# A change to a kernel

A Trainium2 kernel in raw Bass. Each change is traced through the code before it is run; then its result is given, and at the end why.

## The inputs

From the reference program:

~~~python
D_MODEL = 1024
BATCH = 1
SEQ = 256
DEPTH = 1
DEC_BATCH = 8
DEC_SEQ = 4
PAST_LEN = 2048
PAGE_SIZE = 128
D_PLE = 256
MIX_A = D_MODEL // 2
MIX_B = D_MODEL - MIX_A
H_A = 4
DV_A = MIX_A // H_A
DK_A = DV_A // 2
H_B = 4
DV_B = MIX_B // H_B
DK_B = DV_B
N_EXPERTS = 32
TOP_K = 4
D_FF = D_MODEL
SWIGLU_LIMIT = 7.0
SWIGLU_ALPHA = 1.702
CHUNK = 64
EXPERT_BLOCK = 128
LN_EPS = 1e-5
NORM_EPS = 1e-6
LB_FLOOR = 1e-20
DEEPNORM_ALPHA = (2 * DEPTH) ** 0.25
DEEPNORM_BETA = (8 * DEPTH) ** -0.25
SPLIT_SIZES = (H_A * DK_A, H_A * DK_A, MIX_A, MIX_A, H_A, H_A, H_B * DK_B, H_B * DK_B, MIX_B, MIX_B)
N_IN = sum(SPLIT_SIZES)
SPLIT_POINTS = tuple(int(s) for s in np.cumsum(SPLIT_SIZES)[:-1])
kernel_name = 'mlstm_hgrn2_moe_deepnorm_step'
~~~

The reference program's inputs, by name, type and shape:

~~~text
x_prompt: float32 [1, 256, 1024]
x_sample: float32 [8, 4, 1024]
state_mlstm_C: float32 [1, 8, 4, 64, 128]
state_mlstm_n: float32 [1, 8, 4, 64]
state_mlstm_m: float32 [1, 8, 4]
state_hgrn_S: float32 [1, 8, 4, 128, 128]
p_prompt: float32 [1, 1, 256, 256]
p_sample: float32 [1, 8, 4, 256]
ln_in_g: float32 [1024]
ln_in_b: float32 [1024]
w_in: float32 [1, 1024, 3592]
mlstm_ig_bias: float32 [1, 4]
mlstm_fg_bias: float32 [1, 4]
mlstm_norm_g: float32 [1, 512]
hgrn_lb_logits: float32 [1, 512]
hgrn_norm_g: float32 [1, 512]
w_out: float32 [1, 1024, 1024]
ln1_g: float32 [1, 1024]
ln1_b: float32 [1, 1024]
w_router: float32 [1, 1024, 32]
b_router: float32 [1, 32]
w_gate: float32 [1, 32, 1024, 1024]
b_gate: float32 [1, 32, 1024]
w_up: float32 [1, 32, 1024, 1024]
b_up: float32 [1, 32, 1024]
w_down: float32 [1, 32, 1024, 1024]
b_down: float32 [1, 32, 1024]
w_ple_gate: float32 [1, 1024, 1024]
w_ple_proj: float32 [1, 256, 1024]
ln2_g: float32 [1, 1024]
ln2_b: float32 [1, 1024]
~~~

## The kernel

This version passes the check below. Parts that the changes do not touch are left out, as marked.

~~~python
from contextlib import ExitStack
import numpy as np
import concourse.bass as bass
from concourse import mybir
F32 = mybir.dt.float32
BF16 = mybir.dt.bfloat16
I32 = mybir.dt.int32
U32 = mybir.dt.uint32
U8 = mybir.dt.uint8
ALU = mybir.AluOpType
ACT = mybir.ActivationFunctionType
AX_X = mybir.AxisListType.X
P = 128
D = 1024
KT = D // P
NP, NSEQ, TS = 256, 8, 4
NS = NSEQ * TS
NT = NP + NS
TILES = [(0, P), (P, P), (NP, NS)]
H = 4
DKA, DV = 64, 128
NE, TOPK = 32, 4
DPLE = 256
BLK = 64
NPAIR = NE // 2
NXP = (NT * TOPK - 1) // BLK // 2 + 1
NEXTRA = 2 * NXP
NBLK = NE + NEXTRA
# ... lines 29 to 37 stand in the diff
RING = 12
W_GROUPS = [2056, 1544, 2568, 0, 512, 3080, 1024]
IF_COL = 1536
IN_SLOTS = 4 * len(W_GROUPS)
# ... lines 42 to 47 stand in the diff
    p = np.arange(P)[:, None]
    t = np.arange(P)[None, :]
    f = np.zeros((P, CF_W), np.float32)
# ... lines 51 to 60 left out
    for n, half in enumerate(LEVELS):
# ... lines 62 to 64 left out
class Steps:
    def __init__(self, eng, sem):
        self.eng, self.sem, self.n = eng, sem, 0
    def __call__(self, ins):
        self.n += 1
        ins.then_inc(self.sem, 1)
        self.eng.wait_ge(self.sem, self.n)
def trunk_step(nc, a, o):
# ... lines 73 to 81 left out
    with ExitStack() as ctx:
        place = {}
        free = [-(-nc.sbuf_base // 32) * 32]
        def sb(name, shape, dt=F32):
# ... lines 86 to 101 left out
        S = Semaphores()
# ... lines 103 to 106 left out
        xT = sb("xT", [P, KT, NT])
# ... lines 108 to 116 left out
        G = sb("G", [P, H, NT])
# ... lines 118 to 120 left out
        T = [sb("T0", [P, H, NT])]
        EM = sb("EM", [P, H, NT])
        T += [sb(f"T{n}", [P, H, NT]) for n in (1, 2, 3)]
        V = sb("V", [P, 3, D])
        AB, ABs = sb("AB", [P, H, 3, P]), sb("ABs", [NS, H, NS])
        AA, AAs = sb("AA", [P, H, 3, P]), sb("AAs", [NS, H, NS])
        S0 = sb("S0", [P, NSEQ, H, DV])
        C0 = sb("C0", [P, NSEQ, 2, DV])
# ... lines 129 to 160 left out
        sel = [sb(f"sel{n}", [3 * NE, 2, BLK], BF16) for n in range(2)]
# ... lines 162 to 168 left out
        VB = [view(b, 0, NSEQ * DV) for b in (T[1], T[2])]
        KBt = view(AB, 0, 3 * 512).rearrange("p (i n) -> p i n", i=3)
        KAt = view(AA, 0, 3 * 256).rearrange("p (i n) -> p i n", i=3)
        sp_s, cp_s, np_s = view(T[3], 0, 512), view(T[3], 512, 256), view(T[3], 768, 2 + 2 * NSEQ)
        p_in = view(T[1], 0, 3 * DPLE).rearrange("p (i d) -> p i d", i=3)
        pT = view(T[2], 0, 2 * NT).rearrange("p (k t) -> p k t", k=2)
        x1 = over("x1", [P, 3, D], "G", 0, "EM")
        xTe = [over("xTe0", [P, KT, 4 * BLK], "G", 12288, "EM"), over("xTe1", [P, KT, 4 * BLK], "V", 0, "V")]
        g_s = over("g_s", [P, D], "G", 20480, "EM")
        h_s = over("h_s", [P, D], "G", 24576, "EM")
        hTe = over("hTe", [P, KT, 2 * BLK], "G", 28672, "EM")
        y_s = over("y_s", [P, D], "G", 32768, "EM")
        GT = [over(f"GT{n}", [P, NT], "AB", 1152 * n, "AB") for n in range(3)]
        OH = over("OH", [P, 3, 4 * BLK], "AA", 3072, "AA")
        GW = over("GW", [P, 3, 2 * BLK], "AA", 0, "AA")
        ple_w = over("ple_w", [P, 10, P], "ln_g", 0, "ln_b")
        ple = over("ple", [P, NT], "ln_g", 5120, "ln_b")
        ps = ctx.enter_context(nc.psum_tensor("ps", [P, 8, 512], F32))
        ident = cf[:, CF_IDENT:CF_IDENT + P]
# ... lines 188 to 199 left out
        def num_s(g):
            return ps[:, 2 * g, NP:NP + 2 * NS].rearrange("p (b q t) -> p b q t", b=NSEQ, q=2)
# ... lines 202 to 213 left out
        def _(sp):
            used = [0]
            for i, (_, r) in enumerate(TILES):
                sp.dma_start(xs[0:r, i, :], x_src[i]).then_inc(S[f"x_in{i}"], 16)
                if i == 0:
# ... lines 219 to 228 stand in the diff
            for c0 in W_GROUPS:
                for q in range(4):
                    ring_load(w_in[:, 2 * q:2 * q + 2, c0:c0 + 512], True)
            for src in [w_out[k] for k in range(KT)]:
                ring_load(src, False)
            def ple_load(c):
                sp.wait_ge(S["ple_used"], c)
                if c == 0:
                    sp.wait_ge(S["x_norm"], 6)
                sp.dma_start(ple_w[:, 0:KT, :], w_pg[:, :, c * P:(c + 1) * P]).then_inc(S["ple_w_in"], 16)
                sp.dma_start(ple_w[:, KT:KT + 2, :], w_pp[:, :, c * P:(c + 1) * P]).then_inc(S["ple_w_in"], 16)
            for p in range(NPAIR):
                for w in range(3):
# ... lines 242 to 253 stand in the diff
            sp.wait_ge(S["pos_ok"], 1)
            extra = sp.value_load(n_exti[0:1, 0:1], min_val=0, max_val=NXP)
            with sp.If(extra > 0):
                with sp.Fori(0, NXP) as j:
                    with sp.If(extra > j):
                        e = [sp.value_load(blk_ei[0:1, bass.ds(j * 2 + (NE + q), 1)], min_val=0, max_val=NE - 1)
                             for q in range(2)]
                        extra_weights(j, e)
            for i, (_, r) in enumerate(TILES):
                sp.wait_ge(S["x_norm"], 7 + i)
                sp.dma_start(y_dst[i], xs[0:r, i, :]).then_inc(S["y_out"], 16)
            sp.wait_ge(S["y_out"], 48)
        @block.gpsimd
        def _(pool):
            with nc.allow_non_contiguous_dma(reason="small vectors laid out by partition"):
                for n, name in enumerate(("b_gate", "b_up", "b_down")):
                    pool.dma_start(view(T[n], 0, D)[0:NE, :], a[name][0]).then_inc(S["bias_in"], 16)
# ... lines 271 to 295 left out
            nc.gpsimd.tensor_tensor(S0[:, :, :, :], S0[:, :, :, :],
                                    decB[:, :, :].rearrange("p h b -> p b h").unsqueeze(3).to_broadcast([P, NSEQ, H, DV]),
                                    ALU.mult).then_inc(S["old_ok"], 1)
            dec_a = inter[:, :, NS:NS + NSEQ]
            nc.gpsimd.tensor_tensor(C0[:, :, :, :], C0[:, :, :, :],
                                    dec_a.rearrange("p g b -> p b g").unsqueeze(3).to_broadcast([P, NSEQ, 2, DV]),
                                    ALU.mult).then_inc(S["old_ok"], 1)
            nc.gpsimd.tensor_tensor(n0[:, :, :], n0[:, :, :], dec_a, ALU.mult).then_inc(S["old_ok"], 1)
            pool.wait_ge(S["mixed"], 2)
            for n in range(N_VB):
                if n >= len(VB):
                    pool.wait_ge(S["vb_used"], n - len(VB) + 1)
                off = 512 + n * DV if n < H else (n - H) * DV
                nc.gpsimd.tensor_tensor(VB[n % len(VB)][0:NS, :].rearrange("p (b v) -> p b v", b=NSEQ),
                                        V[0:NS, 2, off:off + DV].unsqueeze(1).to_broadcast([NS, NSEQ, DV]),
                                        seq_of.unsqueeze(2).to_broadcast([NS, NSEQ, DV]),
                                        ALU.mult).then_inc(S["vb_ok"], 1)
                if n == 1:
                    pool.wait_ge(S["st_ok"], 2)
                    with nc.allow_non_contiguous_dma(reason="small states laid out by partition"):
                        pool.dma_start(o[5][0, 0].rearrange("h d v -> d h v"),
                                       sp_s.rearrange("p (h v) -> p h v", h=H)).then_inc(S["st_out"], 16)
                        for h in range(H):
                            g, lo = h // 2, 64 * (h % 2)
                            pool.dma_start(o[2][0, 0, h], cp_s[lo:lo + 64, g * DV:(g + 1) * DV]).then_inc(S["st_out"], 16)
                            pool.dma_start(o[3][0, 0, h:h + 1].rearrange("o d -> d o"),
                                           np_s[lo:lo + 64, g:g + 1]).then_inc(S["st_out"], 16)
                            pool.dma_start(o[7][0, :, h].rearrange("b d -> d b"),
                                           np_s[lo:lo + 64, 2 + g * NSEQ:2 + (g + 1) * NSEQ]).then_inc(S["st_out"], 16)
# ... lines 325 to 331 stand in the diff
                    pool.dma_start(o[6][0, :, h].rearrange("b d v -> d b v"), C0[lo:lo + 64, :, g, :]).then_inc(S["st_out"], 16)
                pool.dma_start(o[4][0].rearrange("b h -> h b"), rows[:, 3, NP - 1:NP]).then_inc(S["st_out"], 16)
                pool.dma_start(o[8][0].rearrange("b h -> h b"), rows[:, 3, NP + TS - 1:NT:TS]).then_inc(S["st_out"], 16)
                pool.dma_start(o[9][0].rearrange("b h d v -> d (b h) v"),
                               S0[:, :, :, :].rearrange("p b h v -> p (b h) v")).then_inc(S["st_out"], 16)
            pool.wait_ge(S["ple_added"], KT)
# ... lines 338 to 341 left out
        def _(pe):
            mm = nc.tensor.matmul
            def slot_ready(n):
                pe.wait_ge(slot_full[n % RING], 16 * (n // RING + 1))
            pe.wait_ge(S["const_in"], 16)
            def transpose_x(i, first, bank0, x):
                r = TILES[i][1]
                for q in range(2):
# ... lines 350 to 352 left out
                    dst = ps[:, bank0 + q, 0:4 * r].rearrange("p (k t) -> p k t", k=4)
# ... lines 354 to 361 left out
            def project(c, group, j):
                bank = c % 3
# ... lines 364 to 385 left out
                    pe.sem_inc(S["slots_used"], 1)
# ... lines 387 to 451 left out
            for h in range(H):
                g, lo = h // 2, 64 * (h % 2)
# ... lines 454 to 462 left out
            for h in range(H):
                g, lo = h // 2, 64 * (h % 2)
# ... lines 465 to 518 left out
            for k in range(KT):
# ... lines 520 to 532 left out
                last.then_inc(S["slots_used"], 1)
            pe.wait_ge(S["kbt_ok"], 3)
            pe.wait_ge(S["old_ok"], 3)
            def state_done(last):
                last.then_inc(S["st_mm"], 1)
            def prompt_states():
                for h in range(H):
                    for i in range(2):
                        last = mm(ps[:, 5, h * DV:(h + 1) * DV], KBt[:, i, h * P:(h + 1) * P],
                                  V[:, i, 512 + h * DV:512 + (h + 1) * DV], start=i == 0, stop=i == 1)
                state_done(last)
                for h in range(H):
                    g, lo = h // 2, 64 * (h % 2)
                    for i in range(2):
                        mm(ps[lo:lo + 64, 6, g * DV:(g + 1) * DV], KAt[:, i, h * DKA:(h + 1) * DKA],
                           V[:, i, h * DV:(h + 1) * DV], start=i == 0, stop=i == 1)
                    for i in range(2):
                        mm(ps[lo:lo + 64, 6, 256 + g:257 + g], KAt[:, i, h * DKA:(h + 1) * DKA],
                           ones[:, 0:1], start=i == 0, stop=i == 1)
                mm(ps[:, 6, 320:320 + 2 * NSEQ], ident, n0[:, :, :].rearrange("p g b -> p (g b)"),
                   start=True, stop=False)
                for h in range(H):
                    g, lo = h // 2, 64 * (h % 2)
                    last = mm(ps[lo:lo + 64, 6, 320 + g * NSEQ:320 + (g + 1) * NSEQ],
# ... lines 557 to 583 stand in the diff
                if i == 0:
                    pe.wait_ge(S["router_in"], 32)
                if i == 2:
                    pe.wait_ge(S["logits_ok"], 1)
                for k in range(KT):
                    last = mm(ps[0:r, (4, 7, 4)[i], 0:NE], xT[:, k, t0:t0 + r], w_r[:, k, :],
                              start=k == 0, stop=k == KT - 1)
                last.then_inc(S["router_mm"], 1)
            def transpose_normed(i):
                pe.wait_ge(S["x_norm"], 4 + i)
                pe.wait_ge(S["r1_ok"], 6)
# ... lines 595 to 604 stand in the diff
            route(2)
            pe.wait_ge(S["pick_ok"], 3)
            for i, (_, r) in enumerate(TILES):
# ... lines 608 to 611 left out
            for j, (_, r) in enumerate(TILES):
                last = mm(ps[:, 4, P + 3 * NE:P + 4 * NE], ones[0:r, :], pick[0:r, j, :], start=j == 0, stop=j == 2)
            last.then_inc(S["rank_mm"], 1)
            def gather(buf, k0, nk, bank, c0, w):
                for k in range(k0, k0 + nk):
                    for i, (_, r) in enumerate(TILES):
                        last = mm(ps[:, bank, (k - k0) * w:(k - k0 + 1) * w], x1[0:r, i, k * P:(k + 1) * P],
                                  OH[0:r, i, c0:c0 + w], start=i == 0, stop=i == 2)
                last.then_inc(S["rows_mm"], 1)
            def gates_to_rows(bank):
                for i, (t0, r) in enumerate(TILES):
                    last = nc.tensor.transpose(ps[:, bank, t0:t0 + r], GW[0:r, i, :], ident[0:r, 0:r])
                last.then_inc(S["gt_mm"], 1)
            def combine_unit(n, gt):
                i, halves = (n // 2, (n % 2,)) if n < 4 else (2, (0, 1))
                t0, r = TILES[i]
                for half in halves:
                    lo = 64 * half if n == 4 else 0
# ... lines 630 to 648 stand in the diff
                for k in range(KT):
                    slots = [(PRE + first + 2 * k + q) % RING for q in range(2)]
                    for q, s in enumerate(slots):
                        pe.wait_ge(slot_full[s], p * (16 * PER // RING) + 16 * ((PRE + first + 2 * k + q) // RING + 1))
                    for half in range(2):
# ... lines 654 to 665 stand in the diff
                pe.wait_ge(S["h_ok"], p * 2 + (half + 1))
                for j in range(4):
                    c = (4 * half + j) * P
# ... lines 669 to 743 stand in the diff
                with pe.Fori(0, NXP) as j:
# ... lines 745 to 767 stand in the diff
            step = Steps(act, S["act_steps"])
            def f(out, in_, func, **kw):
                return nc.scalar.activation(out, in_, func, **kw)
# ... lines 771 to 775 left out
            def copy_xT(i, first, bank0):
                t0, r = TILES[i]
                for q in range(2):
                    act.wait_ge(S["xt_mm"], first + 2 * i + q + 1)
                    f(xT[:, 4 * q:4 * q + 4, t0:t0 + r], ps[:, bank0 + q, 0:4 * r].rearrange("p (k t) -> p k t", k=4),
                      ACT.Copy).then_inc(S["xT_ok"], 1)
# ... lines 782 to 787 left out
            def copy_values(base, off):
                for i, (_, r) in enumerate(TILES):
                    act.wait_ge(S["vt_mm"], base + i + 1)
                    f(V[0:r, i, off:off + 512], ps[0:r, 6 + (base + i) % 2, :], ACT.Copy).then_inc(S["v_ok"], 1)
# ... lines 792 to 799 left out
            for c, (buf, j) in enumerate(dest):
# ... lines 801 to 806 left out
                if buf is None:
                    step(f(rows[:, 0, :], ps[0:H, c % 3, 0:NT], ACT.Copy))
                    f(rows[:, 1, :], ps[32:32 + H, c % 3, 0:NT], ACT.Copy).then_inc(S["proj_ok"], 1)
# ... lines 810 to 845 left out
                if 22 <= c < 26:
                    act.wait_ge(S["rbc_mm"], c - 21)
                    f(EM[:, c - 22, :], ps[:, 7, 0:NT], ACT.Copy).then_inc(S["em_ok"], 1)
# ... lines 849 to 868 left out
            def inverse_rms(dst, bank0, done):
                sums = ps[:, bank0:bank0 + 3, :].rearrange("p b n -> p (b n)")[:, 0:H * NT]
                step(f(flat(dst), sums, ACT.Ln, scale=1.0 / DV, bias=eps[:, 1:2]))
                f(flat(dst), flat(dst), ACT.Exp, scale=-0.5).then_inc(done, 1)
# ... lines 873 to 882 left out
            for i, (_, r) in enumerate(TILES):
                f(KBt[0:r, i, :], ps[0:r, 5 + i, :], ACT.Copy).then_inc(S["kbt_ok"], 1)
            def state_out(n):
                act.wait_ge(S["st_mm"], n + 1)
                if n == 0:
                    f(sp_s, ps[:, 5, :], ACT.Copy).then_inc(S["st_ok"], 1)
                elif n == 1:
# ... lines 890 to 900 stand in the diff
                f(gate[0:r, i, :], top_v[0:r, i, 0:TOPK], ACT.Exp, bias=neg_v[0:r, i:i + 1],
                  accum_out=gsum[0:r, i:i + 1]).then_inc(S["gate_exp"], 1)
# ... lines 903 to 922 stand in the diff
            def swish(p):
                act.wait_ge(S["gl_ok"], p + 1)
                f(h_s[:, :], g_s[:, :], ACT.Sigmoid, scale=SWIGLU_ALPHA).then_inc(S["sg_ok"], 1)
            def copy_h(p):
                for half in range(2):
                    act.wait_ge(S["ht_mm"], p * 2 + (half + 1))
# ... lines 929 to 962 stand in the diff
                with act.Fori(0, NXP) as j:
# ... lines 964 to 970 stand in the diff
                        f(GT[0][:, :], ps[:, 7, 0:NT], ACT.Copy).then_inc(S["GT_ok"], 1)
                        swish(p)
                        copy_h(p)
# ... lines 974 to 977 left out
        def _(dve):
# ... lines 979 to 991 left out
            def norm_apply(i, n):
# ... lines 993 to 998 left out
                stt(out, x, mv[0:r, i, 3:4], ln_b[0:r, :], ALU.mult, ALU.add).then_inc(S["x_norm"], 1)
# ... lines 1000 to 1079 left out
            def mix(n):
# ... lines 1081 to 1087 left out
                if half <= 16:
                    def parts(b):
                        return flat(b).rearrange("p (b m) -> p b m", m=2 * half)
                    lo, hi = (slice(None), slice(None), slice(0, half)), (slice(None), slice(None), slice(half, 2 * half))
                else:
                    def parts(b):
                        return b[:, :, 0:NP].rearrange("p h (b m) -> p h b m", m=2 * half)
                    lo = (slice(None),) * 3 + (slice(0, half),)
# ... lines 1096 to 1238 left out
            for i, (_, r) in enumerate(TILES):
                src = ps[0:r, 5 + i // 2, (i % 2) * 256:(i % 2) * 256 + 256]
# ... lines 1241 to 1251 left out
            for i, (_, r) in enumerate(TILES):
                dve.wait_ge(S["router_mm"], i + 1)
                tt(logit[0:r, :], ps[0:r, (4, 7, 4)[i], 0:NE], br[0:r, :], ALU.add).then_inc(S["logits_ok"], 1)
# ... lines 1255 to 1261 left out
                nc.vector.tensor_reduce(pick[0:r, i, :], oneh[0:r, i, :, :].rearrange("p k e -> p e k"),
                                        axis=AX_X, op=ALU.add).then_inc(S["pick_ok"], 1)
# ... lines 1264 to 1267 left out
            def one_hot(g):
                tt(OH[:, :, :].rearrange("p i (e s) -> p i e s", e=4),
                   rows_iota.unsqueeze(1).unsqueeze(1).to_broadcast([P, 3, 4, BLK]),
                   row_of[:, :, 4 * g:4 * g + 4].unsqueeze(3).to_broadcast([P, 3, 4, BLK]), ALU.is_equal).then_inc(S["OH_ok"], 1)
            def gate_matrix(p):
                c0 = 2 * BLK * (p % 2)
                dve.wait_ge(S["OH_ok"], p // 2 + 1)
                tt(GW[:, :, :].rearrange("p i (e s) -> p i e s", e=2),
                   OH[:, :, c0:c0 + 2 * BLK].rearrange("p i (e s) -> p i e s", e=2),
                   gate_of[:, :, 2 * p:2 * p + 2].unsqueeze(3).to_broadcast([P, 3, 2, BLK]), ALU.mult).then_inc(S["GW_ok"], 1)
            def selector(p, buf):
                b = 2 * p
                tt(buf[:, :, :], cf[0:3 * NE, CF_PMOD:CF_PMOD + BLK].unsqueeze(1).to_broadcast([3 * NE, 2, BLK]),
                   blk_e[0:3 * NE, b:b + 2].unsqueeze(2).to_broadcast([3 * NE, 2, BLK]), ALU.is_equal).then_inc(S["sel_ok"], 1)
            def add_shares(p):
                for n in range(5):
# ... lines 1284 to 1286 left out
                    for half in halves:
                        lo = 64 * half if n == 4 else 0
                        x = xs[0:r, i, half * 512:(half + 1) * 512]
# ... lines 1290 to 1303 stand in the diff
                    stt(h_s[:, c], h_s[:, c], 1.0, g_s[:, c], ALU.add, ALU.mult).then_inc(S["h_ok"], 1)
            def ple_gated(c):
                dve.wait_ge(S["ple_sig"], c + 1)
                tt(ple[:, :], ple[:, :], ps[:, 7, 0:NT], ALU.mult).then_inc(S["ple_prod"], 1)
            def ple_add(c):
# ... lines 1309 to 1316 stand in the diff
            for i, (_, r) in enumerate(TILES):
                step(nc.vector.reciprocal(gsum[0:r, i:i + 1], gsum[0:r, i:i + 1]))
                step(ts(gate[0:r, i, :], gate[0:r, i, :], gsum[0:r, i:i + 1], None, ALU.mult))
            for i in range(3):
                sel4 = ext[:, 0:TOPK, :]
                step(tt(sel4, oneh[:, i, :, :], gate[:, i, :].unsqueeze(2).to_broadcast([P, TOPK, NE]), ALU.mult))
                step(nc.vector.tensor_reduce(gate_of[:, i, 0:NE], sel4.rearrange("p k e -> p e k"), axis=AX_X, op=ALU.add))
            gate_matrix(0)
            step(ts(ex[:, 0, :], ex[:, 3, :], float(CHUNKS[0]), None, ALU.is_gt))
            for c in CHUNKS[1:]:
                step(stt(ex[:, 0, :], ex[:, 3, :], float(c), ex[:, 0, :], ALU.is_gt, ALU.add))
            step(nc.vector.tensor_tensor_scan(ex[:, 1, :], ones[:, 0:NE], ex[:, 0, :], 0.0, ALU.mult, ALU.add))
            step(tt(ext[:, :, :], ex[:, 1, :].unsqueeze(1).to_broadcast([P, NEXTRA, NE]),
                    iota[:, 0:NEXTRA].unsqueeze(2).to_broadcast([P, NEXTRA, NE]), ALU.is_le))
            step(nc.vector.tensor_reduce(blk_e[:, NE:NBLK], ext[:, :, :], axis=AX_X, op=ALU.add))
# ... lines 1332 to 1335 left out
            step(tt(ext[:, 1, 0:NXP], ext[:, 0, 0:NXP], ex[:, 1, NE - 1:NE].to_broadcast([P, NXP]), ALU.is_lt))
            step(nc.vector.tensor_reduce(ext[:, 2, 0:1], ext[:, 1, 0:NXP], axis=AX_X, op=ALU.add))
            nc.vector.tensor_copy(n_exti[:, :], ext[:, 2, 0:1]).then_inc(S["pos_ok"], 1)
# ... lines 1339 to 1372 stand in the diff
                with dve.Fori(0, NXP) as j:
                    with dve.If(extra > j):
                        dve.wait_ge(S["cb_added"], j * 5 + 5 * NPAIR)
                        for q in range(2):
                            e = dve.value_load(blk_ci[0:1, bass.ds(j * 2 + (NE + q), 1)], min_val=0, max_val=NE)
                            ts(row_of[:, :, bass.ds(e, 1)], row_of[:, :, bass.ds(e, 1)], -float(BLK), None,
                               ALU.add).then_inc(S["row_moved"], 1)
# ... lines 1380 to 1387 left out
                            if q == 1:
                                last.then_inc(S["GW_ok"], 1)
                        dve.wait_ge(S["GW_ok"], j + (NPAIR + 1))
                        dve.sem_inc(S["OH_ok"], 1)
# ... lines 1392 to 1398 left out
            dve.wait_ge(S["cb_added"], extra * 5 + 5 * NPAIR)
# ... lines 1400 to 1426 left out
~~~

## The check

Each version is built for the chip and then run in the instruction-level simulator with its race detector on. The run must end, and the outputs must be finite and agree with the reference within bounds. A version can fail by a data race, a semaphore race, a deadlock, NaN or inf, wrong values, a read of memory that it has not written, or a refusal by the build. The simulator fills memory that was never written with NaN and refuses most reads of bytes that still belong to an earlier tile. The race detector takes semaphore waits and drains, with what follows from them, as order. Queue order serves between TensorE's matmuls and transposes, except in the row-tile case below; on another engine it does not order a compute instruction's write after an earlier compute instruction's read, whatever the distance. It also counts as data races, when nothing orders them, two engines on one PSUM bank and 32-partition quadrant, reads included; two matmuls from different row tiles of one tiling mode into one bank and quadrant; and two Pool instructions in which different Q7 cores both read or both write the same 16 partitions, the cores being counted from each operand's start partition. A wait on an engine's compute instruction covers its earlier compute instructions. Most reads of SBUF or PSUM bytes last written under another tensor's name are refused, padding included.

## Change 1, to the kernel above

~~~diff
--- before.py
+++ after.py
@@ -29,9 +29,9 @@
 CHUNKS = [BLK * c for c in range(1, -(-NT // BLK))]
 ALPHA = 2.0 ** 0.25
 LN_EPS, NORM_EPS, LB_FLOOR = 1e-5, 1e-6, 1e-20
-STATE_PAIRS = 4
-PLE_PAIR0 = 4
-CB_BANKS = (0, 1, 6, 7, 4)
+STATE_PAIR0, N_STATES = 1, 6
+PLE_PAIR0 = NPAIR - D // P
+CB_BANKS = (6, 7, 6, 7, 6)
 GATHERS = NPAIR - 2
 LIMIT, SWIGLU_ALPHA = 7.0, 1.702
 LEVELS = [1, 2, 4, 8, 16, 32, 64]
@@ -42,6 +42,7 @@
 OUT_SLOT0 = IN_SLOTS
 PRE = OUT_SLOT0 + KT
 PER = 6 * KT
+USED_PER = PER - 6
 CF_IDENT, CF_ONES, CF_TRI, CF_HEAD, CF_PMOD, CF_IOTA, CF_SEQ = 0, 128, 256, 384, 896, 1024, 1088
 CF_W = 1096
 def constant_arrays():
@@ -219,10 +220,20 @@
                     sp.dma_start(ln_g[:, :], a["ln_in_g"].partition_broadcast(P)).then_inc(S["ln1_in"], 16)
                     sp.dma_start(ln_b[:, :], a["ln_in_b"].partition_broadcast(P)).then_inc(S["ln1_in"], 16)
                     sp.dma_start(cf[:, :], a["const_f"]).then_inc(S["const_in"], 16)
+            def slot_free(m, j=None):
+                if m < PRE:
+                    return sp.wait_ge(S["slots_used"], m + 1)
+                p, t = divmod(m - PRE, PER)
+                w, k = t // (2 * KT), t % (2 * KT) // 2
+                if k == KT - 1:
+                    sem, n, per = S[("gate_mm", "up_mm", "y_mm")[w]], 4 * (p + 1), 4
+                else:
+                    sem, n, per = S["slots_used"], PRE + p * USED_PER + w * (2 * KT - 2) + t % (2 * KT) + 1, USED_PER
+                sp.wait_ge(sem, n if j is None else j * per + n)
             def ring_load(src, split):
                 n, s = used[0], used[0] % RING
                 if n >= RING:
-                    sp.wait_ge(S["slots_used"], n - RING + 1)
+                    slot_free(n - RING)
                 dst = ring[:, s, :].rearrange("p (k n) -> p k n", k=2) if split else ring[:, s, :]
                 sp.dma_start(dst, src).then_inc(slot_full[s], 16)
                 used[0] += 1
@@ -242,12 +253,12 @@
                     for k in range(KT):
                         for q in range(2):
                             ring_load(w_ex[w][2 * p + q, k], False)
-                        if w == 1 and k == KT - 2 and 0 <= p + 1 - PLE_PAIR0 < KT:
-                            ple_load(p + 1 - PLE_PAIR0)
+                        if w == 0 and k == KT - 2 and p >= PLE_PAIR0:
+                            ple_load(p - PLE_PAIR0)
             def extra_weights(j, e):
                 for n, (w, k, q) in enumerate((w, k, q) for w in range(3) for k in range(KT) for q in range(2)):
                     s = (PRE + n) % RING
-                    sp.wait_ge(S["slots_used"], j * PER + (PRE + NPAIR * PER + n - RING + 1))
+                    slot_free(PRE + NPAIR * PER + n - RING, j)
                     sp.dma_start(ring[:, s, :],
                                  w_ex[w][bass.ds(e[q], 1), k, :, :].rearrange("e p n -> p (e n)")
                                  ).then_inc(slot_full[s], 16)
@@ -325,7 +336,7 @@
             pool.wait_ge(S["vb_used"], N_VB)
             for i, (_, r) in enumerate(TILES):
                 pool.dma_start(p_in[0:r, i, :], p_src[i]).then_inc(S["p_in"], 16)
-            pool.wait_ge(S["st_ok"], 8)
+            pool.wait_ge(S["sample_added"], N_STATES)
             with nc.allow_non_contiguous_dma(reason="small states laid out by partition"):
                 for h in range(H):
                     g, lo = h // 2, 64 * (h % 2)
@@ -557,27 +568,19 @@
                               KAt[0:NS, 2, h * DKA:(h + 1) * DKA], seq_of, start=False, stop=h >= 2)
                 state_done(last)
             def sample_state(n):
-                b0 = (5, 0, 6, 6, 6, 6)[n]
-                b1 = b0 + 1
-                if n >= 2:
-                    pe.wait_ge(S["st_ok"], 2 + n - 1)
                 heads = [n] if n < H else [2 * (n - H), 2 * (n - H) + 1]
-                for q, bank in enumerate((b0, b1)):
-                    old = S0[:, 4 * q:4 * q + 4, n, :] if n < H else C0[:, 4 * q:4 * q + 4, n - H, :]
-                    last = mm(ps[:, bank, :], ident, old, start=True, stop=False)
-                    for h in heads:
-                        vb = h if n < H else H + h
-                        pe.wait_ge(S["vb_ok"], vb + 1)
+                for h in heads:
+                    vb = h if n < H else H + h
+                    pe.wait_ge(S["vb_ok"], vb + 1)
+                    for q, bank in enumerate((4, 5)):
+                        v = VB[vb % len(VB)][0:NS, q * 512:(q + 1) * 512]
                         if n < H:
-                            last = mm(ps[:, bank, :], KBt[0:NS, 2, h * P:(h + 1) * P],
-                                      VB[vb % len(VB)][0:NS, q * 512:(q + 1) * 512], start=False, stop=True)
+                            last = mm(ps[:, bank, :], KBt[0:NS, 2, h * P:(h + 1) * P], v, start=True, stop=True)
                         else:
                             lo = 64 * (h % 2)
-                            last = mm(ps[lo:lo + 64, bank, :], KAt[0:NS, 2, h * DKA:(h + 1) * DKA],
-                                      VB[vb % len(VB)][0:NS, q * 512:(q + 1) * 512], start=False, stop=True)
-                last.then_inc(S["vb_used"], len(heads))
-                pe.wait_ge(S["vb_used"], (heads[-1] if n < H else H + heads[-1]) + 1)
-                pe.sem_inc(S["st_mm"], 1)
+                            last = mm(ps[lo:lo + 64, bank, :], KAt[0:NS, 2, h * DKA:(h + 1) * DKA], v,
+                                      start=True, stop=True)
+                    last.then_inc(S["vb_used"], 1)
             def route(i):
                 t0, r = TILES[i]
                 pe.wait_ge(S["xT_ok"], 8 + 2 * i)
@@ -595,10 +598,8 @@
                 transpose_x(i, 6, 2, x1)
             prompt_states()
             pe.wait_ge(S["st_ok"], 2)
-            sample_state(0)
             transpose_normed(0)
             route(0)
-            sample_state(1)
             transpose_normed(1)
             transpose_normed(2)
             route(1)
@@ -630,19 +631,21 @@
                     last = mm(ps[lo:lo + r, CB_BANKS[n], :], gt[:, t0:t0 + r], y_s[:, half * 512:(half + 1) * 512],
                               start=True, stop=True)
                 last.then_inc(S["cb_mm"], 1)
-            def ple_products(c):
-                pe.wait_ge(S["ple_w_in"], 32 * (c + 1))
-                for k in range(KT):
-                    mm(ps[:, 6, 0:NT], ple_w[:, k, :], xT[:, k, :], start=k == 0, stop=k == KT - 1)
-                for k in range(2):
-                    last = mm(ps[:, 7, 0:NT], ple_w[:, KT + k, :], pT[:, k, :], start=k == 0, stop=k == 1)
-                last.then_inc(S["ple_used"], 1)
+            def ple_product(c, n):
+                if n == 0:
+                    pe.wait_ge(S["ple_w_in"], 32 * (c + 1))
+                if n < KT:
+                    last = mm(ps[:, 6, 0:NT], ple_w[:, n, :], xT[:, n, :], start=n == 0, stop=n == KT - 1)
+                else:
+                    last = mm(ps[:, 7, 0:NT], ple_w[:, n, :], pT[:, n - KT, :], start=n == KT, stop=n == KT + 1)
+                if n == KT + 1:
+                    last.then_inc(S["ple_used"], 1)
             def ple_transposes(c):
                 pe.wait_ge(S["ple_prod"], c + 1)
                 for i, (t0, r) in enumerate(TILES):
-                    last = nc.tensor.transpose(ps[0:r, 6, i * P:(i + 1) * P], ple[:, t0:t0 + r], ident)
+                    last = nc.tensor.transpose(ps[0:r, 2, i * P:(i + 1) * P], ple[:, t0:t0 + r], ident)
                 last.then_inc(S["ple_t"], 1)
-            def products(p, first, bank0, lhs, w, sel_p, at_k, done):
+            def products(p, first, bank0, lhs, w, sel_p, after_k, done):
                 for half in range(2):
                     mm(ps[:, bank0 + half, :], sel_p[:, :, :].rearrange("p q s -> p (q s)"),
                        bias3[:, w, half * 512:(half + 1) * 512], start=True, stop=False)
@@ -654,12 +657,11 @@
                         for q, s in enumerate(slots):
                             last = mm(ps[64 * q:64 * q + 64, bank0 + half, :], lhs(k, q),
                                       ring[:, s, half * 512:(half + 1) * 512], start=False, stop=k == KT - 1)
-                            if half == 1:
+                            if k == KT - 1:
+                                last.then_inc(done, 1)
+                            elif half == 1:
                                 last.then_inc(S["slots_used"], 1)
-                    if k in at_k:
-                        at_k[k]()
-                pe.wait_ge(S["slots_used"], p * PER + (PRE + first + 2 * KT))
-                pe.sem_inc(done, 1)
+                    after_k(k)
             def x_cols(buf, c0):
                 return lambda k, q: buf[:, k, c0 + 64 * q:c0 + 64 * q + 64]
             def h_transposes(p, half, bank):
@@ -669,75 +671,99 @@
                     last = nc.tensor.transpose(ps[:, bank, j * P:(j + 1) * P], h_s[:, c:c + P], ident)
                 last.then_inc(S["ht_mm"], 1)
             def transpose_p():
-                pe.wait_ge(S["st_ok"], 8)
                 pe.wait_ge(S["p_in"], 48)
                 for i, (t0, r) in enumerate(TILES):
                     for g in range(2):
-                        last = nc.tensor.transpose(ps[:, 6 + g, t0:t0 + r], p_in[0:r, i, g * P:(g + 1) * P], ident[0:r, 0:r])
+                        last = nc.tensor.transpose(ps[:, 4 + g, t0:t0 + r], p_in[0:r, i, g * P:(g + 1) * P], ident[0:r, 0:r])
                 last.then_inc(S["pt_mm"], 1)
+            def nothing(k):
+                pass
+            def beside_gate(p, k):
+                if p == 0:
+                    if k in (1, 3):
+                        gather(xTe[0], 2 * (k - 1), 4, 4 + k // 2, 128, 128)
+                    if k == 5:
+                        pe.wait_ge(S["GW_ok"], 1)
+                        pe.wait_ge(S["xTe_ok"], 2)
+                        gates_to_rows(6)
+                    if k == 6:
+                        pe.wait_ge(S["GW_ok"], 2)
+                        gates_to_rows(7)
+                elif 1 <= k <= 5:
+                    n = k - 1
+                    if n == 0:
+                        pe.wait_ge(S["y_ok"], p)
+                        pe.wait_ge(S["GT_ok"], p)
+                    if n < 2:
+                        pe.wait_ge(S["xTe_ok"], 4 + 4 * min(p, GATHERS))
+                        if p == 1:
+                            pe.wait_ge(S["GT_ok"], 2)
+                        if p > PLE_PAIR0:
+                            pe.wait_ge(S["ple_prod"], p - PLE_PAIR0)
+                    else:
+                        pe.wait_ge(S["cb_added"], 5 * (p - 1) + n - 1)
+                    combine_unit(n, GT[(p - 1) % 3])
+            def beside_up(p, k):
+                if p < GATHERS and k % 2 == 1:
+                    g, n = p // 2 + 1, k // 2
+                    pe.wait_ge(S["OH_ok"], g + 1)
+                    if n < 2:
+                        pe.wait_ge(S["cb_added"], 5 * p)
+                        if p == 0:
+                            pe.wait_ge(S["GT_ok"], 2)
+                    else:
+                        pe.wait_ge(S["xTe_ok"], 4 + 4 * p + n - 1)
+                    gather(xTe[g % 2], 4 * (p % 2) + n, 1, 6 + n % 2, 0, 256)
+                if k == 4:
+                    if p >= 1:
+                        pe.wait_ge(S["y_ok"], p)
+                    if STATE_PAIR0 <= p < STATE_PAIR0 + N_STATES:
+                        sample_state(p - STATE_PAIR0)
+                    if p == PLE_PAIR0 - 1:
+                        transpose_p()
+                if p < GATHERS and k == KT - 1:
+                    if p == 0:
+                        pe.wait_ge(S["xTe_ok"], 4)
+                    if STATE_PAIR0 <= p < STATE_PAIR0 + N_STATES:
+                        pe.wait_ge(S["sample_added"], p - STATE_PAIR0 + 1)
+                    if p == PLE_PAIR0 - 1:
+                        pe.wait_ge(S["pT_ok"], 1)
+                    pe.wait_ge(S["GW_ok"], p + 3)
+                    gates_to_rows(5)
+            def beside_down(p, k):
+                if p >= PLE_PAIR0:
+                    if k == 0:
+                        pe.wait_ge(S["xTe_ok"], 4 + 4 * min(p + 1, GATHERS))
+                        pe.wait_ge(S["cb_added"], 5 * p)
+                        pe.wait_ge(S["pT_ok"], 1)
+                    if k < 5:
+                        ple_product(p - PLE_PAIR0, 2 * k)
+                        ple_product(p - PLE_PAIR0, 2 * k + 1)
+                    if k == KT - 1:
+                        ple_transposes(p - PLE_PAIR0)
             pe.wait_ge(S["OH_ok"], 1)
-            pe.wait_ge(S["st_ok"], 3)
             for n in range(2):
                 gather(xTe[0], 4 * n, 4, 5 + n, 0, 128)
-            pe.wait_ge(S["GW_ok"], 1)
-            gates_to_rows(7)
             for p in range(NPAIR):
-                tile = p - PLE_PAIR0 if 0 <= p - PLE_PAIR0 < KT else None
-                at_g, at_u = {}, {}
-                if p < STATE_PAIRS:
-                    at_g[3] = lambda: sample_state(2 + p)
-                if p == STATE_PAIRS - 1:
-                    at_u[3] = transpose_p
-                if tile is not None:
-                    if tile == 0:
-                        at_g[1] = lambda: pe.wait_ge(S["pT_ok"], 1)
-                    at_g[3] = lambda: ple_products(tile)
-                    at_u[3] = lambda: ple_transposes(tile)
-                if p == 0:
-                    pe.wait_ge(S["GT_ok"], 1)
-                pe.wait_ge(S["xTe_ok"], (2, 4)[p] if p < 2 else 4 + 4 * (p // 2))
+                pe.wait_ge(S["xTe_ok"], (2, 4)[p] if p < 2 else 4 + 8 * (p // 2))
                 pe.wait_ge(S["sel_ok"], p + 1)
-                if p == 0:
-                    pe.wait_ge(S["st_ok"], 4)
                 lhs = x_cols(xTe[p // 2 % 2], 128 * (p % 2))
-                products(p, 0, 0, lhs, 0, sel[p % 2], at_g, S["gate_mm"])
-                pe.wait_ge(S["GT_ok"], min(p + 2, NPAIR) if p >= 1 else 1)
-                products(p, 2 * KT, 2, lhs, 1, sel[p % 2], at_u, S["up_mm"])
-                if p >= 1:
-                    pe.wait_ge(S["y_ok"], p)
-                    pe.wait_ge(S["gl_ok"], p + 1)
-                    if p < STATE_PAIRS:
-                        pe.wait_ge(S["st_ok"], 5 + p)
-                    if p == STATE_PAIRS - 1:
-                        pe.wait_ge(S["pT_ok"], 1)
-                    if tile is not None:
-                        pe.wait_ge(S["ple_added"], tile + 1)
-                    for n in range(5):
-                        combine_unit(n, GT[(p - 1) % 3])
-                if p == 0:
-                    pe.wait_ge(S["st_ok"], 5)
-                    pe.wait_ge(S["GW_ok"], 2)
-                    gates_to_rows(7)
-                    gather(xTe[0], 0, 4, 4, 128, 128)
-                    gather(xTe[0], 4, 4, 6, 128, 128)
-                if p < GATHERS:
-                    g, k0 = p // 2 + 1, 4 * (p % 2)
-                    pe.wait_ge(S["OH_ok"], g + 1)
-                    gather(xTe[g % 2], k0, 2, 5, 0, 256)
-                    pe.wait_ge(S["u_ok"], 2 * p + 2)
-                    gather(xTe[g % 2], k0 + 2, 2, 2, 0, 256)
-                    pe.wait_ge(S["GW_ok"], p + 3)
-                    gates_to_rows(3)
-                if p >= 1:
-                    pe.wait_ge(S["cb_added"], 5 * p)
+                products(p, 0, 0, lhs, 0, sel[p % 2], lambda k: beside_gate(p, k), S["gate_mm"])
+                if p > PLE_PAIR0:
+                    pe.wait_ge(S["ple_added"], p - PLE_PAIR0)
+                products(p, 2 * KT, 2, lhs, 1, sel[p % 2], lambda k: beside_up(p, k), S["up_mm"])
                 for half in range(2):
                     h_transposes(p, half, half)
                 if p < GATHERS:
-                    pe.wait_ge(S["xTe_ok"], 6 + 2 * p)
+                    pe.wait_ge(S["GT_ok"], p + 3)
                 pe.wait_ge(S["hTe_ok"], 2 * p + 2)
-                products(p, 4 * KT, 4, lambda k, q: hTe[:, k, 64 * q:64 * q + 64], 2, sel[p % 2], {}, S["y_mm"])
+                products(p, 4 * KT, 4, lambda k, q: hTe[:, k, 64 * q:64 * q + 64], 2, sel[p % 2],
+                         lambda k: beside_down(p, k), S["y_mm"])
             pe.wait_ge(S["y_ok"], NPAIR)
+            pe.wait_ge(S["ple_prod"], KT)
             for n in range(5):
+                if n >= 2:
+                    pe.wait_ge(S["cb_added"], 5 * (NPAIR - 1) + n - 1)
                 combine_unit(n, GT[(NPAIR - 1) % 3])
             extra = pe.value_load(n_exti[0:1, 0:1], min_val=0, max_val=NXP)
             with pe.If(extra > 0):
@@ -745,23 +771,25 @@
                     with pe.If(extra > j):
                         p = j + NPAIR
                         pe.wait_ge(S["cb_added"], j * 5 + 5 * NPAIR)
+                        pe.wait_ge(S["ple_added"], KT)
                         pe.wait_ge(S["OH_ok"], j + (NPAIR // 2 + 1))
                         for n in range(2):
                             gather(xTe[0], 4 * n, 4, 5 + n, 0, 128)
                         pe.wait_ge(S["GW_ok"], j + (NPAIR + 1))
                         gates_to_rows(7)
-                        pe.wait_ge(S["xTe_ok"], j * 2 + (2 * GATHERS + 6))
+                        pe.wait_ge(S["xTe_ok"], j * 2 + (4 * GATHERS + 6))
                         pe.wait_ge(S["sel_ok"], j + (NPAIR + 1))
-                        products(p, 0, 0, x_cols(xTe[0], 0), 0, sel[0], {}, S["gate_mm"])
-                        products(p, 2 * KT, 2, x_cols(xTe[0], 0), 1, sel[0], {}, S["up_mm"])
-                        pe.wait_ge(S["gl_ok"], j + (NPAIR + 1))
+                        products(p, 0, 0, x_cols(xTe[0], 0), 0, sel[0], nothing, S["gate_mm"])
+                        products(p, 2 * KT, 2, x_cols(xTe[0], 0), 1, sel[0], nothing, S["up_mm"])
                         for half in range(2):
                             h_transposes(p, half, half)
                         pe.wait_ge(S["hTe_ok"], j * 2 + (2 * NPAIR + 2))
-                        products(p, 4 * KT, 4, lambda k, q: hTe[:, k, 64 * q:64 * q + 64], 2, sel[0], {}, S["y_mm"])
+                        products(p, 4 * KT, 4, lambda k, q: hTe[:, k, 64 * q:64 * q + 64], 2, sel[0], nothing, S["y_mm"])
                         pe.wait_ge(S["GT_ok"], j + (NPAIR + 1))
                         pe.wait_ge(S["y_ok"], j + (NPAIR + 1))
                         for n in range(5):
+                            if n >= 2:
+                                pe.wait_ge(S["cb_added"], j * 5 + (5 * NPAIR + n - 1))
                             combine_unit(n, GT[0])
         @block.scalar
         def _(act):
@@ -890,11 +918,6 @@
                     step(f(cp_s, ps[:, 6, 0:256], ACT.Copy))
                     step(f(np_s[:, 0:2], ps[:, 6, 256:258], ACT.Copy))
                     f(np_s[:, 2:2 + 2 * NSEQ], ps[:, 6, 320:320 + 2 * NSEQ], ACT.Copy).then_inc(S["st_ok"], 1)
-                else:
-                    m = n - 2
-                    b0 = (5, 0, 6, 6, 6, 6)[m]
-                    dst = S0[:, :, m, :] if m < H else C0[:, :, m - H, :]
-                    f(dst, ps[:, b0:b0 + 2, :].rearrange("p q (b v) -> p (q b) v", b=4), ACT.Copy).then_inc(S["st_ok"], 1)
             def gates(i):
                 r = TILES[i][1]
                 act.wait_ge(S["top_ok"], i + 1)
@@ -903,20 +926,16 @@
             state_out(0)
             state_out(1)
             norm_scale(0, 4)
-            state_out(2)
             norm_scale(1, 5)
             copy_xT(0, 6, 2)
             norm_scale(2, 6)
-            state_out(3)
             copy_xT(1, 6, 2)
             copy_xT(2, 6, 2)
             for i in range(3):
                 gates(i)
-            def copy_rows(n, dst):
+            def copy_rows(n, dst, src):
                 act.wait_ge(S["rows_mm"], n + 1)
-                f(dst, ps[:, copy_bank(n), :].rearrange("p (k s) -> p k s", k=dst.shape[1]), ACT.Copy).then_inc(S["xTe_ok"], 1)
-            def copy_bank(n):
-                return (5, 6, 4, 6)[n] if n < 4 else (5, 2)[n % 2]
+                f(dst, src.rearrange("p (k s) -> p k s", k=dst.shape[1]), ACT.Copy).then_inc(S["xTe_ok"], 1)
             def copy_gates(n, bank):
                 act.wait_ge(S["gt_mm"], n + 1)
                 f(GT[n % 3][:, :], ps[:, bank, 0:NT], ACT.Copy).then_inc(S["GT_ok"], 1)
@@ -929,34 +948,32 @@
                     f(hTe[:, 4 * half:4 * half + 4, :], ps[:, half, :].rearrange("p (j s) -> p j s", j=4),
                       ACT.Copy).then_inc(S["hTe_ok"], 1)
             def copy_y(p):
-                act.wait_ge(S["y_mm"], p + 1)
+                act.wait_ge(S["y_mm"], p * 4 + 4)
                 f(y_s[:, :], ps[:, 4:6, :].rearrange("p b n -> p (b n)"), ACT.Copy).then_inc(S["y_ok"], 1)
             for n in range(2):
-                copy_rows(n, xTe[0][:, 4 * n:4 * n + 4, 0:128])
-            copy_gates(0, 7)
+                copy_rows(n, xTe[0][:, 4 * n:4 * n + 4, 0:128], ps[:, 5 + n, :])
             for p in range(NPAIR):
-                tile = p - PLE_PAIR0 if 0 <= p - PLE_PAIR0 < KT else None
                 if p >= 1:
                     copy_y(p - 1)
-                if p < STATE_PAIRS:
-                    state_out(4 + p)
-                if tile is not None:
-                    act.wait_ge(S["ple_used"], tile + 1)
+                else:
+                    for n in range(2):
+                        copy_rows(2 + n, xTe[0][:, 4 * n:4 * n + 4, 128:256], ps[:, 4 + n, :])
+                    for n in range(2):
+                        copy_gates(n, 6 + n)
+                swish(p)
+                for n in range(4):
+                    if p < GATHERS:
+                        k = 4 * (p % 2) + n
+                        copy_rows(4 + 4 * p + n, xTe[(p // 2 + 1) % 2][:, k:k + 1, :], ps[:, 6 + n % 2, 0:256])
+                    if n == 1 and p == PLE_PAIR0 - 1:
+                        act.wait_ge(S["pt_mm"], 1)
+                        f(pT[:, :, :], ps[:, 4:6, 0:NT], ACT.Copy).then_inc(S["pT_ok"], 1)
+                if p < GATHERS:
+                    copy_gates(p + 2, 5)
+                copy_h(p)
+                if p >= PLE_PAIR0:
+                    act.wait_ge(S["ple_used"], p - PLE_PAIR0 + 1)
                     f(ple[:, :], ps[:, 6, 0:NT], ACT.Sigmoid).then_inc(S["ple_sig"], 1)
-                swish(p)
-                if p == STATE_PAIRS - 1:
-                    act.wait_ge(S["pt_mm"], 1)
-                    f(pT[:, :, :], ps[:, 6:8, 0:NT], ACT.Copy).then_inc(S["pT_ok"], 1)
-                if p == 0:
-                    copy_gates(1, 7)
-                    for n in range(2):
-                        copy_rows(2 + n, xTe[0][:, 4 * n:4 * n + 4, 128:256])
-                if p < GATHERS:
-                    g, k0 = p // 2 + 1, 4 * (p % 2)
-                    for n in range(2):
-                        copy_rows(4 + 2 * p + n, xTe[g % 2][:, k0 + 2 * n:k0 + 2 * n + 2, :])
-                    copy_gates(p + 2, 3)
-                copy_h(p)
             copy_y(NPAIR - 1)
             extra = act.value_load(n_exti[0:1, 0:1], min_val=0, max_val=NXP)
             with act.If(extra > 0):
@@ -964,7 +981,7 @@
                     with act.If(extra > j):
                         p = j + NPAIR
                         for n in range(2):
-                            act.wait_ge(S["rows_mm"], j * 2 + (2 * GATHERS + 5 + n))
+                            act.wait_ge(S["rows_mm"], j * 2 + (4 * GATHERS + 5 + n))
                             f(xTe[0][:, 4 * n:4 * n + 4, 0:128], ps[:, 5 + n, :].rearrange("p (k s) -> p k s", k=4),
                               ACT.Copy).then_inc(S["xTe_ok"], 1)
                         act.wait_ge(S["gt_mm"], j + (NPAIR + 1))
@@ -1290,14 +1307,14 @@
                         last = tt(x, x, ps[lo:lo + r, CB_BANKS[n], :], ALU.add)
                     last.then_inc(S["cb_added"], 1)
             def gate_half(p):
-                dve.wait_ge(S["gate_mm"], p + 1)
+                dve.wait_ge(S["gate_mm"], p * 4 + 4)
                 ts(g_s[:, :], ps[:, 0:2, :].rearrange("p b n -> p (b n)"), LIMIT, None, ALU.min).then_inc(S["gl_ok"], 1)
                 dve.wait_ge(S["sg_ok"], p + 1)
                 tt(g_s[:, :], g_s[:, :], h_s[:, :], ALU.mult).then_inc(S["gs_ok"], 1)
             def up_half(p):
-                dve.wait_ge(S["up_mm"], p + 1)
                 dve.wait_ge(S["gs_ok"], p + 1)
                 for half in range(2):
+                    dve.wait_ge(S["up_mm"], p * 4 + (2 * half + 2))
                     c = slice(half * 512, (half + 1) * 512)
                     ts(h_s[:, c], ps[:, 2 + half, :], LIMIT, -LIMIT, ALU.min, ALU.max).then_inc(S["u_ok"], 1)
                     dve.wait_ge(S["u_ok"], p * 2 + (half + 1))
@@ -1309,8 +1326,13 @@
                 dve.wait_ge(S["ple_t"], c + 1)
                 for i, (_, r) in enumerate(TILES):
                     x = xs[0:r, i, c * P:(c + 1) * P]
-                    last = tt(x, x, ps[0:r, 6, i * P:(i + 1) * P], ALU.add)
+                    last = tt(x, x, ps[0:r, 2, i * P:(i + 1) * P], ALU.add)
                 last.then_inc(S["ple_added"], 1)
+            def sample_add(n):
+                dve.wait_ge(S["vb_used"], n + 1 if n < H else 2 * n - 2)
+                old = S0[:, :, n, :] if n < H else C0[:, :, n - H, :]
+                dve.wait_ge(S["old_ok"], 3)
+                tt(old, old, ps[:, 4:6, :].rearrange("p q (b v) -> p (q b) v", b=4), ALU.add).then_inc(S["sample_added"], 1)
             one_hot(0)
             selector(0, sel[0])
             dve.wait_ge(S["gate_exp"], 3)
@@ -1339,34 +1361,32 @@
             for i, (_, r) in enumerate(TILES):
                 step(ts(xs[0:r, i, :], x1[0:r, i, :], ALPHA, None, ALU.mult))
             for p in range(NPAIR):
-                tile = p - PLE_PAIR0 if 0 <= p - PLE_PAIR0 < KT else None
                 if p == 0:
                     dve.wait_ge(S["gt_mm"], 1)
                     gate_matrix(1)
-                if p >= 1:
-                    dve.wait_ge(S["y_mm"], p)
-                if p + 1 < NPAIR:
-                    selector(p + 1, sel[(p + 1) % 2])
-                if 1 <= p < GATHERS:
-                    if p % 2 == 0:
-                        dve.wait_ge(S["rows_mm"], 4 + 2 * p)
-                        dve.wait_ge(S["gt_mm"], p + 2)
-                        one_hot(p // 2 + 1)
-                    dve.wait_ge(S["gt_mm"], p + 2)
-                    gate_matrix(p + 2)
-                if tile is not None:
-                    ple_gated(tile)
-                gate_half(p)
-                if tile is not None:
-                    ple_add(tile)
-                up_half(p)
-                if p == 0:
+                    selector(1, sel[1])
                     dve.wait_ge(S["rows_mm"], 4)
                     dve.wait_ge(S["gt_mm"], 2)
                     one_hot(1)
                     gate_matrix(2)
                 else:
                     add_shares(p - 1)
+                gate_half(p)
+                if STATE_PAIR0 <= p < STATE_PAIR0 + N_STATES:
+                    sample_add(p - STATE_PAIR0)
+                up_half(p)
+                if p + 1 < GATHERS:
+                    dve.wait_ge(S["gt_mm"], p + 3)
+                    if p % 2 == 1:
+                        dve.wait_ge(S["rows_mm"], 8 + 4 * p)
+                        one_hot((p + 1) // 2 + 1)
+                    gate_matrix(p + 3)
+                if 1 <= p and p + 1 < NPAIR:
+                    dve.wait_ge(S["y_mm"], 4 * p)
+                    selector(p + 1, sel[(p + 1) % 2])
+                if p >= PLE_PAIR0:
+                    ple_gated(p - PLE_PAIR0)
+                    ple_add(p - PLE_PAIR0)
             add_shares(NPAIR - 1)
             extra = dve.value_load(n_exti[0:1, 0:1], min_val=0, max_val=NXP)
             with dve.If(extra > 0):
~~~

### Trace

1. Hunks in order.
- Constants: `STATE_PAIR0, N_STATES = 1, 6`; `PLE_PAIR0 = 16 - 8 = 8`; `CB_BANKS = (6, 7, 6, 7, 6)`; `USED_PER = 42`; PRE = 36, PER = 48, GATHERS = 14.
- SP: `slot_free` waits on `slots_used` or `gate_mm/up_mm/y_mm`; `ple_load` moves to w == 0.
- Pool: state stores wait on `sample_added` 6.
- PE: `sample_state` writes banks 4, 5; `ple_product` split; `ple_transposes` to bank 2; `products` raises `done` four times; `transpose_p` to banks 4, 5; new `beside_*` hooks; pair loop; extra loop counts.
- ACT: fewer `state_out`; new copy order and banks; `y_mm` at 4p+4.
- DVE: new counts, `sample_add`, reordered loop.

2. Ring counts. `slots_used` per product: 7 k × 2 q = 14, three products give 42. Slot m = 36 (p 0, w 0, t 0) waits 37, the first increment. For w = 1, k = 0, q = 1: 36+14+1+1 = 52, the second of the up product. For k = 7 the four `done` increments give 4(p+1), covering both halves. Extra: m = PRE+768+n−12, n < 12 gives p = 15, w = 2; j·42 or j·4 advances one pair. The counts agree. One instruction carries one increment, by `if/elif`.

3. `xTe_ok`/`rows_mm`. Gathers: 2 before the loop, 2 in `beside_gate(0)`, 4 per p < 14: total 4+56 = 60. Extra waits 4·14+6 = 62 and 61+n agree. Pair 2 needs 12 = 4+8; pair 15 needs 4+56 = 60. All are reachable.

4. First gathers, banks 5 and 6. The wait `st_ok` 3 is removed, but `st_ok` 2 precedes, and it covers ACT's reads of banks 5 and 6. `beside_gate(0)` k = 1 writes bank 4, which holds the `rank_mm` result read by DVE. The readers are left out; `OH_ok` 1 follows `row_of`, which plausibly derives from it. k = 3 writes bank 5 after `xTe_ok` 2. `gates_to_rows(6)` and `(7)` follow `xTe_ok` 2 and `GW_ok`, the latter after DVE's logits read of bank 7. `gate_matrix(1)` waits `gt_mm` 1. Closed as far as printed.

5. Deadlock at p = 0, 1? `gate_matrix(2)` waits `gt_mm` 2 (k = 6 of gate). ACT copies rows 2, 3, gates 0, 1, then `swish(0)` needs `gl_ok` 1. `beside_up(0)` needs `OH_ok` 2, `GT_ok` 2, `xTe_ok` 5, 6; ACT reaches those after `swish(0)`, which needs only `gate_mm` 4. `gates_to_rows(5)` waits `xTe_ok` 4 and `GW_ok` 3, raised before `gate_half(0)`. At p = 1, `cb_added` 5(p−1)+n−1 is 1 for n = 2: unit 0 added before bank 6 is rewritten. `sample_added` comes before `up_half` and needs `vb_used` from up k = 4. `GW_ok` p+3 is raised at the end of DVE trip p−1. No cycle.

6. Banks 6/7 hand-over. Combine n < 2 waits `xTe_ok` 4+4p, all gathers of pair p−1 copied. Gathers n < 2 wait `cb_added` 5p; n = 2 waits 4+4p+1 (copy of n = 0, bank 6), n = 3 waits copy of n = 1. PLE products wait all copies and `cb_added` 5p. Next combine waits `ple_prod`, which follows `ple_sig`. Bank 7 is read by DVE while ACT reads bank 6 only. Closed by those waits.

7. Banks 4/5. Up k = 4 waits `y_ok` p before `sample_state` or `transpose_p`. `gates_to_rows(5)` waits `sample_added` or `pT_ok`. The down product waits `GT_ok` p+3, so bank 5 is copied; bank 4 is covered by the same earlier waits. For p = 14, 15 `y_ok` p suffices. `sample_add(4)` waits `vb_used` 6, n = 5 waits 8: heads 2 each after 4. `start=True` on partitions 0–63 and 64–127 touches different quadrants.

8. Banks 0/1 and 2/3. `h_transposes` waits `h_ok`, after DVE's `gate_half` read of 0:2. Gate(p+1) follows `hTe_ok` 2p+2. Up(p+1) follows `h_ok` 2p+2. `ple_transposes` into bank 2 follows `h_ok`; up(p+1) waits `ple_added`. In `up_half`, half 0 waits `up_mm` 4p+2: at k = 7 half 0 issues q = 0, 1 on bank 2, then half 1 writes bank 3 only. No shared bank. `beside_up` k = 7 writes bank 5.

9. SBUF reuse. Does `swish(p)` overwrite `h_s` while transposes of p−1 read it? It follows `copy_h(p−1)`, which waited `ht_mm`. `g_s` in `gate_half(p)`: `gate_mm` follows `h_ok`. `copy_y(p)` overwrites `y_s`: `y_mm` follows the combines on PE. `GT[(p+2)%3]` is `GT[(p−1)%3]`, combined in gate(p), before `gt_mm`. `xTe[g%2]` for p = 2 is `xTe[0]`, last read in up(1), before the gather. `one_hot` at odd p waits `rows_mm` 8+4p; its write after DVE's own `gate_matrix(p+2)` read is ordered by `gt_mm` p+3, which followed `GW_ok` p+3. `selector(p+1)` waits `y_mm` 4p. `sel_ok` counts: 0, 1, then 2..15.

10. `ple`. Sigmoid(c+1) follows `ple_used` c+2, later on PE than `ple_transposes(c)`. `ple_load(c)` waits `ple_used` c at gate loads of pair p; PE's down(p−1) needs only earlier slots. `ple_load(0)` over `ln_g` waits `x_norm` 6. Closed.

11. `p_in`, `pT` over T[1], T[2] (VB). Pool loads `p_in` after `vb_used` 8, reached at p = 6. `pT` is written after `pt_mm`, after `p_in` 48. Same tensors through `view`. Pool's VB waits `vb_used` n−1 fit one increment per head.

12. Overlays. `GT` lies over AB (KBt, bytes 0–3455); `GW`, `OH` over AA (KAt); `xTe1` over V at 0 for 8·256·4 = 8192 bytes if fp32. Samples read `KBt[0:NS, 2]` at bytes 4096–6143, clear of GT. `KAt[:, 2]` is 2048–3071; GW ends at 1536, OH starts at 3072: clear. `V[0:NS, 2]` starts at byte 8192: clear. Are the writes of `GT[0]` and `xTe1` ordered after `prompt_states` reads? `gt_mm` and `rows_mm` follow on PE. `OH`/`GW` writes by DVE follow `router_mm`.

13. `xs` on DVE: `add_shares` and `ple_add` both read-modify-write `xs`. `ple_add(c)` (trip p) after `add_shares(p−1)`: `ple_t` follows PE's `cb_added` 5p wait. `add_shares(p)` after `ple_add(p−8)`: it waits `cb_mm` (line left out; per unit, by the bank reuse). PE's combine waits `ple_prod` only; `ple_added` is waited before up, after the combines of gate(p+1). At p = 8: `ple_add(0)` writes `xs[:, 0, 0:128]`; the next DVE instruction, unit 0 of `add_shares(8)`, reads and writes `xs[0:128, 0, 0:512]`. Its `cb_mm` chain does not pass through `ple_added` 1. In the old order `up_half` stood between, and PE waited `ple_added` tile+1 before the combines; that wait is removed.

14. Does anything close step 13? The skill's VectorE page states a same-engine read-after-write is not safe without a semaphore. Lines 1284–1286 must define `i, halves` and `r` and wait on `cb_mm`, and the diff does not touch them. In the old order PE waited `ple_added` tile+1 before the combines, so no `ple_added` wait was needed in `add_shares`. For c = 0 `ple_add` writes tiles 0, 1, 2, with two instructions between the write of tile 0 and the read of tile 0. No printed wait orders it.

15. Weighing. Counts, banks and overlays close. The one open access is `xs` at pair 8→9, `ple_add` write against `add_shares` read and write, unordered on every schedule. The check's text names only write-after-read as unordered by queue; `ple_add` also reads those bytes, so the later write is such a case. Forecast: a data race.

Verdict before the run: it fails with a data race (chance of passing: 17 in 100).

### Result

The version failed with a data race.

~~~text
RaceCondition: Single-core race (core 0)
READ(xs_50) without proper synchronization with prior op WRITE(xs_50) which is DVE instruction #397, but this READ is only synchronized with DVE instructions through #396.
Prior Instruction I-8126 : DVE TensorTensor wait:S[ple_t]>=1 out=[dt.float32@xs_50_set:[[3072, 128], [1, 128]]] in=[dt.float32@xs_50_set:[[3072, 128], [1, 128]], dt.float32@ps_set+1024:[[4096, 128], [1, 128]]] op=AluOpType.add 
Current Instruction I-8130 : DVE TensorTensor wait:S[cb_mm]>=41 out=[dt.float32@xs_50_set:[[3072, 128], [1, 512]]] in=[dt.float32@xs_50_set:[[3072, 128], [1, 512]], dt.float32@ps_set+3072:[[4096, 128], [1, 512]]] op=AluOpType.add  update:S[cb_added]++1
~~~

## Trying a fix

Step 13 found it: I-8126 is `ple_add(0)`, tile 0 (`ple_t` 1); I-8130 is unit 0 of `add_shares(8)` (`cb_mm` 41 = 5·8 + 1). #397 outruns coverage through #396. DVE must wait on `ple_added`; waiting inside `ple_add` covers every pair and the last `add_shares`.

~~~diff
--- before.py
+++ after.py
@@ -1329,4 +1329,5 @@
                     last = tt(x, x, ps[0:r, 2, i * P:(i + 1) * P], ALU.add)
                 last.then_inc(S["ple_added"], 1)
+                dve.wait_ge(S["ple_added"], c + 1)
             def sample_add(n):
                 dve.wait_ge(S["vb_used"], n + 1 if n < H else 2 * n - 2)
~~~

The wait sits behind the increment it counts, so it cannot block, and it covers all three tile writes before any later `xs` access. The opposite direction already runs through `cb_added` 5p, PE and `ple_t`. No count or space changes. The remaining risk is a fault that the early stop hid, in pairs 9 to 15 or the extra blocks; their printed counts and bank hand-overs close, so passing is likely. Chance of passing: 86 in 100.

The patched version passed the check.

The run confirms the cure in the simulator (the patched version was not run on a chip). The wait supplies the missing order on `xs` for every c, and the rest of the change stays. Waiting on `ple_added` in place of `ple_prod` before PE's combines, after the loop too, is another place to mend; it was not run.

## Why change 1 failed

The rule comes from the message and the check's text: on DVE, queue order does not order a read after an earlier write; a semaphore wait or a drain must. Before the change, PE's wait on `ple_added` tile + 1 stood ahead of the combines, so `cb_mm` carried the order. The new wait on `ple_prod` reaches only `ple_gated`, which precedes the adds.

Chip: the Trainium skill, "VectorE: DVE Perf Modes", measures stale reads between consecutive DVE ops and says one intervening op removes them. The reported pair has two between. For c from 4 to 7 unit 1 reads tile 0's columns, with three between. The reads of tiles 1 and 2 are already ordered, since PE waits on `cb_added` of unit 0 or a later one before it issues units 2 to 4. By that measurement likely only the checker objects (not run).

The trace in hindsight. The forecast was right. Step 13 decided it: it named the exact pair and the removed `ple_added` wait. Its "the next DVE instruction" holds only after the whole of `ple_add(0)`: the adds of tiles 1 and 2 stand between, as step 14 counts. Step 15 is too narrow: it calls pair 8→9 the one open access, but the same gap stands on tile 0 between `ple_add(c)` and the following `add_shares` for every c from 0 to 7; the message reports the first. Step 15 also argued from write-after-read, while the message reports the read-after-write of the same pair, the rule cited in step 14. That step omitted the page's remark that one intervening DVE op removes the stale read. Steps 13 and 14 rested on the left-out lines of `add_shares`; the message shows `cb_mm` as the only wait on the reading instruction. Step 4 guessed at the left-out readers of bank 4; the patched version keeps those lines and passed, which settles the doubt for the checker. Step 5 is wrong in detail: DVE raises `OH_ok` 2 and ACT raises `GT_ok` 2 before `swish(0)`, and `swish(0)` also depends, through `gl_ok` 1, on DVE's waits for `rows_mm` 4 and `gt_mm` 2. Only the copies for `xTe_ok` 5 and 6 come after it, and its finding of no cycle holds.

To carry over. When a change moves or drops a wait on one engine, check whether two accesses of the same bytes, at least one of them a write, on another engine where queue order does not serve were ordered only through it. Follow the later access's semaphore chain back and see whether it reaches the earlier access or stops short of it.
